# A change to a kernel

A Trainium2 kernel in Tile. Each change is traced through the code before it is run; then its result is given, and at the end why.

## The inputs

From the reference program:

~~~python
D_MODEL = 2048
BATCH = 1
SEQ = 512
DEPTH = 1
N_MIXERS = 4
D_FF = 4 * D_MODEL
NORM_EPS = 1e-6
FNET_GROUPS = 8
FNET_GC = D_MODEL // FNET_GROUPS
CONV_WIDTH = 31
GRID_W = 64
NA_HEADS = 16
NA_HEAD_DIM = D_MODEL // NA_HEADS
NA_WIN_H = 8
NA_WIN_W = 16
NA_QCOLS = 16
NA_KBAND = 2 * NA_WIN_W
S5_GC = 16
S5_GROUPS = D_MODEL // S5_GC
S5_STATE = 64
kernel_name = "hybrid_fnet_conformer_natten_s5_encoder"
~~~

The reference program's inputs, by name, type and shape:

~~~text
x: float32 [1, 512, 2048]
mix_norm: float32 [1, 2048]
fnet_w: float32 [1, 2048, 2048]
fnet_b: float32 [1, 2048]
conv_w_in: float32 [0, 2048, 4096]
conv_b_in: float32 [0, 4096]
conv_w_dw: float32 [0, 31, 2048]
conv_b_dw: float32 [0, 2048]
conv_ln_g: float32 [0, 2048]
conv_ln_b: float32 [0, 2048]
conv_w_out: float32 [0, 2048, 2048]
conv_b_out: float32 [0, 2048]
na_w_qkv: float32 [0, 2048, 6144]
na_q_gain: float32 [0, 128]
na_k_gain: float32 [0, 128]
na_rpb: float32 [0, 16, 15, 31]
na_w_o: float32 [0, 2048, 2048]
s5_w_in: float32 [0, 2048, 2048]
s5_a_re: float32 [0, 2, 128, 64]
s5_a_im: float32 [0, 2, 128, 64]
s5_log_dt: float32 [0, 2, 128]
s5_b_re: float32 [0, 2, 128, 64, 16]
s5_b_im: float32 [0, 2, 128, 64, 16]
s5_c_re: float32 [0, 2, 128, 16, 64]
s5_c_im: float32 [0, 2, 128, 16, 64]
s5_d: float32 [0, 128, 16]
s5_w_glu: float32 [0, 2048, 4096]
mlp_norm: float32 [1, 2048]
mlp_w1: float32 [1, 2048, 8192]
mlp_w2: float32 [1, 8192, 2048]
~~~

## The kernel

This version passes the check below.

~~~python
from contextlib import ExitStack
import numpy as np
import concourse.bass as bass
import concourse.tile as tile
from concourse import mybir
from concourse._compat import with_exitstack
F32 = mybir.dt.float32
F32R = mybir.dt.float32r
AF = mybir.ActivationFunctionType
ALU = mybir.AluOpType
P = 128
S = 512
D = 2048
DFF = 8192
G = 8
GC = D // G
EPS = 1e-6
NP = 258
NQ = 256
NT = P + 2 + P
NF = D // P
ZR = 40
AHEAD = 2
WARM = 10
WL0_AFTER = 11
FOLDS = (4, 5, 6, 7)
LOWS = (9, 9)
START = "zxc"
ADDED = (0, 1, 2)
SUM_AT = 5
HIGH0 = (6, 7)
SPLIT_WX = 11
X_COLS = 3
X_SPLIT = 5
HIGH1 = 2
LOW1 = (3, 3)
RAW_V = (0, 2, 4)
ORDERED = (mybir.EngineType.PE, mybir.EngineType.Activation, mybir.EngineType.DVE, mybir.EngineType.Pool)
NU = 64
RUNS = [(1, 0, 1), (2, 0, 2), (3, 0, 3)] + [(p, 4 * j + p, 4) for j in range(3) for p in range(4)]
RUNS += [(0, 12, 4), (1, 13, 3), (2, 14, 2), (3, 15, 1)]
UNITS2 = [(i, p, q, q == at, q == at + n - 1) for i, (p, at, n) in enumerate(RUNS) for q in range(at, at + n)]
BLK = 7 * 256
T1, T3, B11, T4, T2, B21, B22, B12 = range(8)
U1, U3, U2, U4, A11, A21, A22, A12 = range(8)
PRODUCTS2 = (("P1", 0, 0, A11), ("P2", 0, 1, A21), ("P4", 0, 2, U4), ("P6", 1, 2, U2), ("P7", 1, 0, U3), ("P5", 1, 3, U1), ("P3", 1, 1, A22))
PRODUCTS = (("P1", 0, 0, B11), ("P2", 0, 1, B21), ("P4", 0, 2, T4), ("P6", 1, 2, T2), ("P7", 1, 0, T3), ("P5", 1, 3, T1), ("P3", 1, 1, B22))
ROW_AT = [61, 62, 64, 65, 67, 68, 70, 72, *range(73, 120, 2)]
ASIDE_AT = (106, 110, 114, 118)
ORTHO = 1.0 / float(np.sqrt(S * GC))
_A = np.arange(128)
_B = np.r_[128, 255:128:-1]
_GROUPS = np.arange(G)[:, None] * GC
_COLS = (_GROUPS[:, :, None] + np.stack([_A, _B])[None]).ravel()
_HALF = np.arange(128)
_FIRST = np.r_[_HALF, 128, 256 - _HALF[1:]]
_ORDER = np.r_[_FIRST, S - _FIRST[1:], 256]
_C1 = [("cc", P + 1), ("ss", P - 1)]
_C2 = [("tab", 4 * NT), ("zq", 1), ("sx", 1)]
_C3 = [("ex", G * P)]
def _offsets(parts):
    off, at = {}, 0
    for name, n in parts:
        off[name] = at
        at += n
    return off, at
def _constants():
    c = np.arange(P)
    odd = (c % 2).astype(np.float64)
    cc = np.cos(2 * np.pi * ((c[:, None] * c[None, :]) % GC) / GC)
    cc[0] = 1 - odd
    cc[:, 0] = 1 - odd
    ss = np.sin(2 * np.pi * ((c[:, None] * c[None, :]) % GC) / GC)
    c1 = [cc, odd[:, None], ss[:, 1:]]
    kp = np.r_[_HALF, 128, 0]
    kq = np.r_[128, _HALF[1:]]
    tabs = []
    for t in range(4):
        n = _ORDER.reshape(2, P, 2)[t // 2, :, t % 2, None]
        tabs += [np.cos(2 * np.pi * ((n * kp) % S) / S) * ORTHO, np.sin(2 * np.pi * ((n * kq) % S) / S) * ORTHO]
    zq = np.ones((P, 1))
    zq[0] = 0.0
    sx = np.where((np.arange(P)[:, None] % 16) < G, 1.0, -1.0)
    c2 = [*tabs, zq, sx]
    ex = np.zeros((P, G, P))
    for g in range(G):
        ex[g, g] = odd
        ex[32 + g, g] = odd
    c3 = [ex.reshape(P, G * P)]
    return [np.concatenate(v, 1).astype(np.float32) for v in ([np.eye(P)], c1, c2, c3)]
@with_exitstack
def fnet_mlp_kernel(ctx: ExitStack, tc, xt, xz, g2t, bt, wl, wx, w1, w2, c0, c1, c2, c3, act_d, acc_d, out):
    nc = tc.nc
    small = ctx.enter_context(tc.tile_pool(name="small", bufs=1))
    wraw = ctx.enter_context(tc.tile_pool(name="wraw", bufs=2))
    wspl = ctx.enter_context(tc.tile_pool(name="wspl", bufs=2))
    tmp = ctx.enter_context(tc.tile_pool(name="tmp", bufs=1))
    mix = ctx.enter_context(tc.tile_pool(name="mix", bufs=2))
    ps = ctx.enter_context(tc.tile_pool(name="ps", bufs=8, space=bass.MemoryType.PSUM))
    keep = ctx.enter_context(tc.tile_pool(name="keep", bufs=1))
    def f32(t):
        return t.bitcast(F32)
    def bank():
        return ps.tile([P, 512], F32, name="ps")
    def load_w(src):
        raw = wraw.tile([P, D], F32, name="raw", tag="raw")
        nc.sync.dma_start(out=raw, in_=src)
        return raw
    def w_tiles():
        hi = wspl.tile([P, D], F32R, name="w_hi", tag="w_hi")
        lo = wspl.tile([P, D], F32R, name="w_lo", tag="w_lo")
        return hi, lo
    def split_w(raw, hi=None, lo=None):
        if hi is None:
            hi, lo = w_tiles()
        nc.scalar.copy(out=hi, in_=raw)
        nc.vector.tensor_tensor(out=lo, in0=raw, in1=f32(hi), op=ALU.subtract)
        return hi, lo
    def mm3(out_ps, l_hi, l_lo, r_hi, r_lo, start, stop):
        nc.tensor.matmul(out_ps, l_hi, r_hi, start=start, stop=False)
        nc.tensor.matmul(out_ps, l_hi, r_lo, start=False, stop=False)
        nc.tensor.matmul(out_ps, l_lo, r_hi, start=False, stop=stop)
    def rsqrt(v, r, y, t):
        nc.scalar.activation(out=t, in_=v, func=AF.Sqrt)
        nc.vector.reciprocal(out=y, in_=t)
        nc.vector.tensor_tensor(out=t, in0=y, in1=y, op=ALU.mult)
        nc.vector.tensor_tensor(out=t, in0=t, in1=v, op=ALU.mult)
        nc.vector.tensor_scalar(out=t, in0=t, scalar1=-0.5, scalar2=1.5, op0=ALU.mult, op1=ALU.add)
        nc.vector.tensor_tensor(out=r, in0=y, in1=t, op=ALU.mult)
        return r
    def in_program_order(first):
        info = mybir.DependencyInfo(mybir.DependencyClass.NoSync, mybir.DependencyReason.DATA)
        ahead = {}
        for ins in nc.cur_bb.bb.instructions[first:]:
            if ins.engine in ORDERED:
                if ins.engine in ahead:
                    tc.add_manual_dep(ins, ahead[ins.engine], info, reason="program order")
                ahead[ins.engine] = ins.name
    start = len(nc.cur_bb.bb.instructions)
    warm = small.tile([P, 1], F32, name="warm")
    nc.vector.memset(warm, 1.0)
    nc.scalar.activation(out=warm, in_=warm, func=AF.Sqrt)
    all_ones = small.tile([P, P], F32, name="all_ones")
    nc.vector.memset(all_ones, 1.0)
    idle_ps = bank()
    for _ in range(WARM):
        nc.tensor.matmul(idle_ps[:, :P], all_ones, all_ones, start=True, stop=True)
    sums = tmp.tile([P, D], F32, name="sums", tag="sums")
    c0_sb = small.tile([P, P + NF], F32, name="c0_sb")
    g2_sb = small.tile([P, NF], F32, name="g2_sb")
    b_sb = small.tile([P, NF], F32, name="b_sb")
    blk_a = ctx.enter_context(tc.tile_pool(name="blk_a", bufs=3, side="right"))
    def columns(n):
        t = blk_a.tile([P, 3602], F32R, name="cols", tag="blk_a")
        at = 0
        def take(w):
            nonlocal at
            at += w
            return t[:, at - w:at]
        return take
    take = [columns(i) for i in range(3)]
    p_hi = [take[0](NP) for g in range(G)]
    p_lo = [take[1](NP) for g in range(G)]
    qs = [take[g // 5](NQ) for g in range(15)] + [take[2](NQ)]
    q_hi, q_lo = qs[:G], qs[G:]
    xs = take[0](NP)
    wxs = take[2](D)
    ph = tc.alloc_tile_pool(name="ph", bufs=1, side="right")
    ph2 = tc.alloc_tile_pool(name="ph2", bufs=2, side="right")
    o1, n1 = _offsets(_C1)
    o2, n2 = _offsets(_C2)
    o3, n3 = _offsets(_C3)
    ident, g1_sb = c0_sb[:, :P], c0_sb[:, P:]
    c1_sb = ph.tile([P, n1], F32, name="c1_sb")
    c2_sb = ph.tile([P, n2], F32, name="c2_sb")
    ex_r = ph.tile([P, G * P], F32R, name="ex_r")
    x3 = [keep.tile([P, 3, S], F32, name="x3", tag="x3", bufs=5) for _ in range(5)]
    x1 = [x3[f // 3][:, f % 3] for f in range(NF - 1)] + [keep.tile([P, S], F32, name="x15", tag="x15")]
    xz_sb = ph.tile([P, 2 * S + 2], F32, name="xz_sb")
    z8 = ph.tile([P, S], F32R, name="z8")
    wx_raw = ph.tile([P, 256], F32, name="wx_raw")
    wx_hi = ph.tile([P, 256], F32R, name="wx_hi")
    wx_lo = ph.tile([P, 256], F32R, name="wx_lo")
    early_raw = []
    nc.sync.dma_start(out=c0_sb, in_=c0)
    nc.scalar.dma_start(out=x1[1], in_=xt[P:2 * P, :])
    for what in START:
        if what == "x":
            nc.sync.dma_start(out=x1[0], in_=xt[0:P, :])
        elif what == "z":
            nc.scalar.dma_start(out=xz_sb[0:ZR], in_=xz)
        elif what == "c":
            nc.sync.dma_start(out=c1_sb, in_=c1)
    for f in range(2, NF):
        nc.sync.dma_start(out=x1[f], in_=xt[f * P:(f + 1) * P, :])
        if f == WL0_AFTER:
            early_raw.append(load_w(wl[0]))
    nc.vector.memset(f32(ex_r), 0.0)
    nc.vector.memset(f32(z8), 0.0)
    nc.gpsimd.memset(f32(wxs), 0.0)
    nc.gpsimd.dma_start(out=ex_r[0:ZR], in_=c3[0:ZR, o3["ex"]:o3["ex"] + G * P])
    for t in [*p_hi, *p_lo, xs]:
        nc.gpsimd.memset(f32(t)[:, 257:NP], 0.0)
    nc.sync.dma_start(out=c2_sb, in_=c2)
    nc.sync.dma_start(out=wx_raw, in_=wx.rearrange("r (b c) -> (r b) c", b=8))
    early_raw.append(load_w(wl[1]))
    ccx = c1_sb[:, o1["cc"]:o1["cc"] + P + 1]
    ssx = c1_sb[:, o1["ss"]:o1["ss"] + P - 1]
    tab = c2_sb[:, o2["tab"]:o2["tab"] + 4 * NT]
    zq = c2_sb[:, o2["zq"]:o2["zq"] + 1]
    sx = c2_sb[:, o2["sx"]:o2["sx"] + 1]
    def chunk(v, t):
        return v.rearrange("p (h k q) -> p h q k", h=2, q=2)[:, t // 2, t % 2]
    H = D // 2
    raw = ph.tile([P, G, 4, 256], F32, name="raw")
    ms = ph.tile([P, 4, G], F32, name="ms")
    ones = ph.tile([P, 2], F32, name="ones")
    nc.vector.memset(ones, 1.0)
    nc.vector.memset(ms, 0.0)
    quads = [wspl.tile([P, D], F32, name=f"sq{i}", tag=("w_hi", "w_lo")[i]) for i in range(2)]
    added = [quads[i // 4][:, i % 4 * S:(i % 4 + 1) * S] for i in range(8)]
    def add_squares(g):
        if g in ADDED:
            i = 2 * ADDED.index(g)
            for k in (0, 1):
                if i + k:
                    nc.vector.tensor_tensor(out=added[0], in0=added[0], in1=added[i + k], op=ALU.add)
    def square_sums():
        vp = bank()[:, :8]
        for t in range(4):
            nc.tensor.matmul(vp[:, 2 * t:2 * t + 2], chunk(added[0], t), ones, start=True, stop=True)
        nc.vector.tensor_copy(out=ms[:, :, ADDED[0]], in_=vp.rearrange("p (t k) -> p t k", k=2)[:, :, 0])
    def transposes(g):
        if g in ADDED:
            return None
        tp = [bank(), bank()]
        for i in range(2):
            for t in range(4):
                o = (t % 2) * 256 + i * P
                nc.tensor.transpose(out=tp[t // 2][:, o:o + P], in_=chunk(x1[2 * g + i], t), identity=ident)
        return tp
    def squares(g, tp):
        if g in ADDED:
            i = 2 * ADDED.index(g)
            for k in (0, 1):
                nc.scalar.activation(out=added[i + k], in_=x1[2 * g + k], func=AF.Square)
            return
        for t in range(4):
            v = tp[t // 2][:, t % 2 * 256:t % 2 * 256 + 256]
            nc.scalar.activation(out=v, in_=v, func=AF.Square, accum_out=ms[:, t, g:g + 1])
    def fold_channels(g):
        xa, xb = x1[2 * g], x1[2 * g + 1]
        s = ph2.tile([P, S], F32, name="s", tag="s")
        ee = ph2.tile([P, S], F32, name="ee")
        oo = ph2.tile([P, S], F32, name="oo")
        ga = g1_sb[:, 2 * g:2 * g + 1]
        nc.scalar.mul(out=s, in_=xb, mul=g1_sb[:, 2 * g + 1:2 * g + 2])
        nc.vector.scalar_tensor_tensor(out=oo, in0=xa, scalar=ga, in1=s, op0=ALU.mult, op1=ALU.subtract)
        zeros = zero_rows() if g == 0 else iter([])
        next(zeros, None)
        nc.vector.scalar_tensor_tensor(out=ee, in0=xa, scalar=ga, in1=s, op0=ALU.mult, op1=ALU.add)
        next(zeros, None)
        return ee, oo
    def zero_rows():
        z0, z1 = xz_sb[0:ZR, 0:S], xz_sb[0:ZR, S:2 * S]
        nc.scalar.mul(out=z1, in_=z1, mul=xz_sb[0:ZR, 2 * S + 1:2 * S + 2])
        nc.vector.scalar_tensor_tensor(
            out=z0, in0=z0, scalar=xz_sb[0:ZR, 2 * S:2 * S + 1], in1=z1, op0=ALU.mult, op1=ALU.subtract
        )
        yield
        nc.scalar.copy(out=z8[0:ZR], in_=z0)
        nc.vector.tensor_tensor(out=z8[32:ZR], in0=z0[32:ZR], in1=f32(z8)[32:ZR], op=ALU.subtract)
        yield
    def channel_dft(g, ee, oo):
        banks = [bank(), bank()]
        for t in range(4):
            o = (t % 2) * 256 + P + 1
            nc.tensor.matmul(banks[t // 2][:, o:o + P - 1], chunk(oo, t), ssx, start=True, stop=True)
        yield
        for t in range(4):
            o = (t % 2) * 256
            pb = banks[t // 2]
            nc.tensor.matmul(pb[:, o:o + P + 1], chunk(ee, t), ccx, start=True, stop=False)
            nc.tensor.matmul(pb[:, o:o + P], chunk(z8, t), ex_r[:, g * P:(g + 1) * P], start=False, stop=True)
        yield banks
    def keep_raw(g, banks):
        for h in range(2):
            copy = nc.vector.tensor_copy if h == 0 and g in RAW_V else nc.scalar.copy
            copy(out=raw[:, g, 2 * h:2 * h + 2], in_=banks[h].rearrange("p (t k) -> p t k", t=2))
    def split_wx():
        nc.scalar.copy(out=wx_hi, in_=wx_raw)
        nc.vector.tensor_tensor(out=wx_lo, in0=wx_raw, in1=f32(wx_hi), op=ALU.subtract)
        for o, part in ((0, wx_hi), (32, wx_hi), (64, wx_lo)):
            nc.gpsimd.dma_start(out=wxs[o:o + 2 * G].rearrange("r (b c) -> r b c", b=8), in_=part)
    def scale_tables():
        mv = ph.tile([P, 4], F32, name="mv")
        nc.vector.reduce_sum(out=mv, in_=ms, axis=mybir.AxisListType.X)
        nc.vector.tensor_scalar(out=mv, in0=mv, scalar1=1.0 / D, scalar2=EPS, op0=ALU.mult, op1=ALU.add)
        r1 = rsqrt(mv, *(ph.tile([P, 4], F32, name=f"{v}1") for v in ("r", "y", "t")))
        for t in (1, 0, 2, 3):
            ts = tab[:, t * NT:(t + 1) * NT]
            if t % 3:
                nc.vector.tensor_scalar(out=ts, in0=ts, scalar1=r1[:, t:t + 1], scalar2=None, op0=ALU.mult)
            else:
                nc.scalar.mul(out=ts, in_=ts, mul=r1[:, t:t + 1])
    def parity_products(lhs, lo, width):
        bk = bank()
        outs = bk[:, 0:width], bk[:, width:2 * width]
        for odd in (1, 0):
            for t in (odd, 3 - odd):
                nc.tensor.matmul(outs[odd], lhs(t), tab[:, t * NT + lo:t * NT + lo + width], start=t < 2, stop=t >= 2)
        return outs
    def cos_columns(even, odd, tag="ee"):
        full = ph2.tile([P, NP], F32, name="full", tag=tag)
        nc.vector.tensor_tensor(out=full[:, 0:P], in0=even[:, 0:P], in1=odd[:, 0:P], op=ALU.add)
        nc.vector.tensor_tensor(out=full[:, P + 1:256], in0=even[:, 1:P], in1=odd[:, 1:P], op=ALU.subtract)
        nc.vector.tensor_tensor(
            out=full[:, P:257:P], in0=even[:, P:P + 2], in1=odd[:, P:P + 2], op=ALU.subtract
        )
        return full[:, :257]
    def sin_columns(even, odd):
        full = ph2.tile([P, NP], F32, name="full", tag="oo")
        nc.vector.tensor_tensor(out=full[:, 0:P], in0=odd, in1=even, op=ALU.add)
        nc.vector.tensor_tensor(out=full[:, P:256], in0=odd, in1=even, op=ALU.subtract)
        return full[:, :256]
    def odd_columns(odd_ps):
        odd = ph2.tile([P, P + 2], F32, name="odd", tag="odd", bufs=4)[:, :odd_ps.shape[1]]
        nc.scalar.copy(out=odd, in_=odd_ps)
        return odd
    def position_dft(g):
        cp = parity_products(lambda t: raw[:, g, t, 0:P], 0, P + 2)
        sp = parity_products(lambda t: raw[:, g, t, P:], P + 2, P)
        return cp, sp
    def position_columns(cp, sp):
        c_odd, s_odd = odd_columns(cp[1]), odd_columns(sp[1])
        return cos_columns(cp[0], c_odd), sin_columns(sp[0], s_odd)
    def position_split(g, fp, fq):
        nc.scalar.copy(out=p_hi[g][:, :257], in_=fp)
        nc.scalar.mul(out=q_hi[g], in_=fq, mul=zq)
        nc.vector.tensor_tensor(out=p_lo[g][:, :257], in0=fp, in1=f32(p_hi[g])[:, :257], op=ALU.subtract)
        nc.vector.scalar_tensor_tensor(out=q_lo[g], in0=fq, scalar=zq, in1=f32(q_hi[g]), op0=ALU.mult, op1=ALU.subtract)
    def fold_parts(raw_w, n):
        fw = sums[:, n % 2 * H:(n % 2 + 1) * H]
        nc.vector.tensor_tensor(out=fw, in0=raw_w[:, :H], in1=raw_w[:, H:], op=ALU.add)
        yield
        nc.vector.tensor_tensor(out=raw_w[:, :H], in0=raw_w[:, :H], in1=raw_w[:, H:], op=ALU.subtract)
        yield fw, raw_w[:, :H]
    def fold(f):
        if f < NF:
            return list(fold_parts(load_w(wl[f]), f))[1]
        return None
    def split_high(hi, src, parts=(0, 1)):
        w = src[0].shape[1]
        for i in parts:
            nc.scalar.copy(out=hi[:, i * w:(i + 1) * w], in_=src[i])
    def split_low(src, hi, lo, i):
        w = src[0].shape[1]
        cs = slice(i * w, (i + 1) * w)
        nc.vector.tensor_tensor(out=lo[:, cs], in0=src[i], in1=f32(hi[:, cs]), op=ALU.subtract)
    channels = {}
    pending = {}
    folded = {}
    w_split = {}
    folds = [fold_parts(v, n) for n, v in enumerate(early_raw)]
    def fold_step(i):
        v = next(folds[i // 2])
        if i % 2:
            folded[i // 2] = v
    def fillers(g):
        if g == SPLIT_WX:
            split_wx()
        for i in range(4):
            if g == FOLDS[i]:
                fold_step(i)
        if g == HIGH0[0]:
            w_split[0] = w_tiles()
        for i in range(2):
            if g == HIGH0[i]:
                split_high(w_split[0][0], folded[0], (i,))
        for i in range(2):
            if g == LOWS[i]:
                split_low(folded[0], *w_split[0], i)
    channels[0] = fold_channels(0)
    tps = {0: transposes(0)}
    dft0 = channel_dft(0, *channels.pop(0))
    next(dft0)
    tps[1] = transposes(1)
    for g in range(G):
        if g and g + 1 < G:
            tps[g + 1] = transposes(g + 1)
        if g + 1 < G:
            channels[g + 1] = fold_channels(g + 1)
        squares(g, tps.pop(g))
        if g == G - 1:
            scale_tables()
        if g >= AHEAD:
            keep_raw(g - AHEAD, pending.pop(g - AHEAD))
        add_squares(g)
        if g == SUM_AT and ADDED:
            square_sums()
        *_, pending[g] = dft0 if g == 0 else channel_dft(g, *channels.pop(g))
        fillers(g)
    fillers(8)
    for g in sorted(pending)[:-1]:
        keep_raw(g, pending.pop(g))
    fillers(9)
    banks_f = (bank(), bank())
    def linear_p(f, gs, mp):
        hi, lo = w_split[f]
        for g in gs:
            cs = slice(g * P, (g + 1) * P)
            mm3(mp[:, :NP], hi[:, cs], lo[:, cs], p_hi[g], p_lo[g], g == 0, False)
    def linear_x(f, mp):
        nc.tensor.matmul(mp[:, :NP], wxs[:, f * P:(f + 1) * P], xs, start=False, stop=True)
    def linear_q(f, gs, mq):
        hi, lo = w_split[f]
        for g in gs:
            cs = slice(H + g * P, H + (g + 1) * P)
            mm3(mq[:, :NQ], hi[:, cs], lo[:, cs], q_hi[g], q_lo[g], g == 0, g == G - 1)
    mp, mq = banks_f
    xcol = ph.tile([P, 4, 16, G], F32, name="xcol")
    src = raw[:, :, :, P].rearrange("p g t -> p t g").unsqueeze(2)
    pend = {g: position_dft(g) for g in range(2)}
    cols = {}
    for g in range(G + 1):
        if g < G:
            cols[g] = position_columns(*pend.pop(g))
        if g == 0:
            keep_raw(G - 1, pending.pop(G - 1))
            nc.vector.tensor_copy(out=xcol, in_=src.broadcast_to([P, 4, 16, G]))
        fillers(g + 10)
        if g == HIGH1:
            w_split[1] = w_tiles()
            split_high(w_split[1][0], folded[1], (0,))
        if g == HIGH1 + 1:
            split_high(w_split[1][0], folded[1], (1,))
        for i in range(2):
            if g == LOW1[i]:
                split_low(folded[1], *w_split[1], i)
        if g:
            position_split(g - 1, *cols.pop(g - 1))
        if g == X_COLS:
            full = cos_columns(even, odd_columns(odd), "s")
        if g == X_SPLIT:
            nc.scalar.mul(out=xs[:, :257], in_=full, mul=sx)
            nc.vector.scalar_tensor_tensor(
                out=xs[32:64, :257], in0=full[32:64], scalar=sx[32:64], in1=f32(xs)[32:64, :257], op0=ALU.mult, op1=ALU.subtract
            )
        if g + 2 < G:
            pend[g + 2] = position_dft(g + 2)
        if g == 0:
            even, odd = parity_products(lambda t: xcol[:, t].rearrange("p a b -> p (a b)"), 0, P + 2)
        if g:
            linear_p(0, [g - 1], mp)
            linear_q(0, [g - 1], mq)
        if g == G:
            linear_x(0, mp)
    nc.sync.dma_start(out=g2_sb, in_=g2t)
    nc.sync.dma_start(out=b_sb, in_=bt)
    ph2.release()
    ph.release()
    blk_b = ctx.enter_context(tc.tile_pool(name="blk_b", bufs=5, side="right"))
    def block(i):
        return (blk_a if i % 8 < 3 else blk_b).tile(
            [P, 2 * BLK], F32R, name="blk", tag="blk_a" if i % 8 < 3 else "blk_b"
        )
    total = bank()
    pairs = [None] * 8
    sq = [None] * NF
    def square(f):
        if f % 4 == 0:
            tile4 = mix.tile([P, 4, S], F32, name="sq", tag="mix")
            sq[f:f + 4] = [tile4[:, i] for i in range(4)]
        nc.scalar.activation(out=sq[f], in_=x1[f], func=AF.Square)
    def add_square(f):
        for t in range(4):
            nc.tensor.matmul(
                total[:, 2 * t:2 * t + 2], sq[f][:, t * P:(t + 1) * P], all_ones[:, :2],
                start=f == 0 and t == 0, stop=f == NF - 1 and t == 3, skip_group_check=True,
            )
    def split_pos(f):
        if f % 2 == 0:
            pairs[f // 2] = block(f // 2 + 3)
        o = (B21 if f % 2 else B11) * 256
        hi, lo = (pairs[f // 2][:, k * BLK + o:k * BLK + o + S] for k in range(2))
        nc.scalar.mul(out=hi, in_=x1[f], mul=g2_sb[:, f:f + 1])
        yield
        nc.vector.scalar_tensor_tensor(out=lo, in0=x1[f], scalar=g2_sb[:, f:f + 1], in1=f32(hi), op0=ALU.mult, op1=ALU.subtract)
        yield
    def sub(out, a, b):
        return nc.vector.tensor_tensor(out=out, in0=a, in1=b, op=ALU.subtract)
    def add(out, a, b):
        return nc.vector.tensor_tensor(out=out, in0=a, in1=b, op=ALU.add)
    def combined(t):
        return t[:, :6].rearrange("p (a b) k -> p a (b k)", a=2)[:, :, :S]
    def make_pair(i):
        t = mix.tile([P, 8, 256], F32, name="halves", tag="mix")
        for f in (2 * i, 2 * i + 1):
            to = t[:, B21:B22 + 1] if f % 2 else t[:, B11:B12 + 1:B12 - B11]
            nc.scalar.mul(out=to, in_=x1[f].rearrange("p (t k) -> p t k", t=2), mul=g2_sb[:, f:f + 1])
        sub(t[:, T1:T3 + 1], t[:, B12].unsqueeze(1).broadcast_to([P, 2, 256]), t[:, B11:B22 + 1:B22 - B11])
        sub(t[:, T2], t[:, B11], t[:, T3])
        sub(t[:, T4], t[:, B21], t[:, T2])
        hi, lo = (combined(pairs[i][:, k * BLK:(k + 1) * BLK].rearrange("p (s k) -> p s k", k=256)) for k in range(2))
        yield
        nc.scalar.copy(out=hi, in_=combined(t))
        yield
        sub(lo, combined(t), f32(hi))
        yield
    def evacuate(f, mp, mq):
        bf = b_sb[:, f:f + 1]
        xx = x1[f]
        both = bass.AP(tensor=mp.tensor, offset=mp.offset, ap=[mp.ap[0], (1, 2), (1, 256)])
        xv = xx.rearrange("p (t k) -> p t k", t=2)
        yield nc.vector.scalar_tensor_tensor(out=xv, in0=both, scalar=bf, in1=xv, op0=ALU.add, op1=ALU.add)
        yield nc.vector.tensor_tensor(out=xx[:, 1:256], in0=xx[:, 1:256], in1=mq[:, 1:256], op=ALU.subtract)
        yield nc.vector.tensor_tensor(out=xx[:, 256:511], in0=xx[:, 256:511], in1=mq[:, 1:256], op=ALU.add)
    raws = {}
    quads_of = {}
    def load_unit(n):
        if n < 2 * NU:
            raws[n] = load_w(w1[n] if n < NU else w2[n - NU])
    def high_part(n):
        if 4 <= n < 2 * NU:
            quads_of[n] = [keep.tile([P, 3, S], F32R, name="a_hi", tag="x3", bufs=5)], []
            nc.scalar.copy(out=quads_of[n][0][0], in_=raws[n].rearrange("p (s k) -> p s k", s=4)[:, :3])
    def prepare(n):
        if n >= 2 * NU:
            return
        if n < 4:
            quads_of[n] = split_w(raws.pop(n))
            return
        r = raws.pop(n).rearrange("p (s k) -> p s k", s=4)
        hi, lo = quads_of[n]
        lo.append(keep.tile([P, 3, S], F32R, name="a_lo", tag="x3", bufs=5))
        hi.append(wspl.tile([P, 4, S], F32R, name="b_hi", tag="w_hi"))
        lo.append(wspl.tile([P, 4, S], F32R, name="b_lo", tag="w_lo"))
        outer, inner = slice(0, 4, 3), slice(1, 3)
        sub(lo[0], r[:, :3], f32(hi[0]))
        sub(r[:, 0], r[:, 3], r[:, 0])
        add(r[:, 3], r[:, 3], r[:, 2])
        nc.scalar.copy(out=hi[1][:, outer], in_=r[:, outer])
        add(r[:, 2], r[:, 0], r[:, 2])
        sub(r[:, 1], r[:, 1], r[:, 2])
        nc.scalar.copy(out=hi[1][:, inner], in_=r[:, inner])
        yield
        for part in (outer, inner):
            sub(lo[1][:, part], r[:, part], f32(hi[1])[:, part])
        yield
    def multiply_plain(n, banks):
        hi, lo = quads_of.pop(n)
        for i, parts in enumerate(((0, 1), (3, 2))):
            for v in range(2):
                if n == 0:
                    banks[i, v] = bank()
                for k in range(2):
                    for j, part in enumerate(parts):
                        o = part * S + (2 * k + v) * P
                        b = pairs[2 * n + k]
                        at = (B21 if j else B11) * 256
                        mm3(
                            banks[i, v], hi[:, o:o + P], lo[:, o:o + P], b[:, at:at + S], b[:, BLK + at:BLK + at + S],
                            n == 0 and k == 0 and j == 0, n == 3 and k == 1 and j == 1,
                        )
    def multiply(n, banks, blocks, products, opening, closing):
        hi, lo = quads_of.pop(n)
        for name, part, slot, mov in products:
            if opening:
                banks[name] = bank()
            for v in range(2):
                out_ps = banks[name][:, v * 256:(v + 1) * 256]
                for k, b in enumerate(blocks):
                    cs = slice((2 * k + v) * P, (2 * k + v + 1) * P)
                    w_hi, w_lo = hi[part][:, slot, cs], lo[part][:, slot, cs]
                    m_hi, m_lo = b[:, mov * 256:(mov + 1) * 256], b[:, BLK + mov * 256:BLK + (mov + 1) * 256]
                    first, end = opening and v == 0 and k == 0, closing and v == 1 and k == 1
                    for i, (w, m) in enumerate(((w_hi, m_hi), (w_hi, m_lo), (w_lo, m_hi))):
                        nc.tensor.matmul(
                            out_ps, w, m, start=first and i == 0, stop=end and i == 2, skip_group_check=True
                        )
    def first_copy(banks, act):
        nc.scalar.copy(out=act[:, 0], in_=banks["P1"])
    def gather(banks, act):
        c11, c21, c22, c12 = (act[:, i] for i in range(4))
        add(c12, banks["P6"], c11)
        add(c11, banks["P2"], c11)
        add(c22, banks["P7"], c12)
        add(c21, banks["P4"], c22)
        add(c12, banks["P5"], c12)
        add(c22, banks["P5"], c22)
        add(c12, banks["P3"], c12)
    def gather_plain(banks, act, r2):
        for i in range(2):
            for v in range(2):
                o = v * 256
                to = act[:, 1:3, o:o + 256] if i else act[:, 0:4:3, o:o + 256]
                two = [t.rearrange("p (t k) -> p t k", t=2) for t in (banks[i, v], r2)]
                nc.vector.scalar_tensor_tensor(out=to, in0=two[0], scalar=0.0, in1=two[1], op0=ALU.max, op1=ALU.mult)
    def activate(p, act, r2):
        for h in range(2 if p else 0):
            v = act[:, 2 * h:2 * h + 2].rearrange("p s (t k) -> p (s t) k", t=2)
            rr = r2[:, h * 256:(h + 1) * 256].unsqueeze(1).broadcast_to([P, 4, 256])
            nc.vector.scalar_tensor_tensor(out=v, in0=v, scalar=0.0, in1=rr, op0=ALU.max, op1=ALU.mult)
        nc.scalar.activation(out=act, in_=act, func=AF.Square)
        for v in range(2):
            to = act_d[2 * p + v].rearrange("q (s k) -> q s k", s=4)
            nc.scalar.dma_start(out=to, in_=act[:, :, v * 256:(v + 1) * 256])
    folded[2] = fold(2)
    for f in range(NF):
        if f:
            mp, mq = bank(), bank()
            gs = range(G)
            linear_p(f, gs, mp)
            linear_x(f, mp)
            linear_q(f, gs, mq)
        if f > 1:
            add_square(f - 2)
        n = f + 2
        if n < NF:
            w_split[n] = w_tiles()
            split_high(w_split[n][0], folded[n])
        if f == NF - 1:
            list(prepare(0))
        ev = evacuate(f, mp, mq)
        for i in range(2):
            next(ev)
            if n < NF:
                split_low(folded[n], *w_split[n], i)
        for _ in ev:
            pass
        pos = split_pos(f) if f < 10 else iter([])
        next(pos, None)
        square(f)
        p, h, v = f // 4, f % 4 // 2, f % 2
        to = out[p].rearrange("q (s v k) -> q s v k", s=4, v=2)[:, :, v]
        nc.sync.dma_start(out=to[:, 1:3] if h else to[:, 0:4:3], in_=x1[f].rearrange("q (t k) -> q t k", t=2))
        if f + 3 < NF:
            folded[f + 3] = fold(f + 3)
        next(pos, None)
        if f == NF - 3:
            load_unit(0)
            load_unit(1)
    add_square(NF - 2)
    add_square(NF - 1)
    load_unit(2)
    def norm_scale():
        v, r, y, t = (small.tile([P, 4], F32, name=f"n{i}") for i in range(4))
        nc.vector.tensor_scalar(
            out=v, in0=total[:, 0:8:2], scalar1=1.0 / D, scalar2=EPS, op0=ALU.mult, op1=ALU.add
        )
        rsqrt(v, r, y, t)
        wide = sums[:, :S]
        nc.scalar.copy(out=wide.rearrange("p (t k) -> p t k", t=4), in_=r.unsqueeze(2).broadcast_to([P, 4, P]))
        yield
        across = bank()
        for i in range(4):
            cs = slice(i * P, (i + 1) * P)
            nc.tensor.matmul(across[:, cs], wide[:, cs], ident, start=True, stop=True)
        r2 = keep.tile([P, S], F32, name="r2")
        nc.scalar.copy(out=r2, in_=across)
        yield r2
    rows = {}
    mixed = [None] * 32
    def load_row(k):
        rows[k] = tmp.tile([P, 8, 256], F32, name="row", tag="sums")
        nc.sync.dma_start(out=rows[k][:, A11:], in_=act_d[k].rearrange("q (s k) -> q s k", s=4))
    def make_row(k):
        t = rows.pop(k)
        sub(t[:, U1:U3 + 1], t[:, A12].unsqueeze(1).broadcast_to([P, 2, 256]), t[:, A11:A22 + 1:2])
        sub(t[:, U2], t[:, A11], t[:, U3])
        sub(t[:, U4], t[:, A21], t[:, U2])
        mixed[k] = block(k + 11)
        hi, lo = (mixed[k][:, i * BLK:(i + 1) * BLK] for i in range(2))
        src = t[:, :A12].rearrange("p s k -> p (s k)")
        nc.scalar.copy(out=hi, in_=src)
        yield
        sub(lo, src, f32(hi))
        yield
    KEPT = (("P1", "P4", "P7", "P6"), ("P2", "P5", "P3"))
    def parts_of(p):
        yield acc_d[p][:, :4 * S]
        yield acc_d[p][:, 4 * S:]
    def put_aside(p, banks, anew):
        tiles = [mix.tile([P, 4, S], F32, name="aside", tag="mix") for _ in KEPT]
        for at, (name, *_) in enumerate(PRODUCTS2):
            if at == 4:
                yield
            for t, names in zip(tiles, KEPT):
                if name in names:
                    nc.scalar.copy(out=t[:, names.index(name)], in_=banks[name])
        for t, names, to in zip(tiles, KEPT, parts_of(p)):
            src = t[:, :len(names)].rearrange("p s k -> p (s k)")
            if anew:
                nc.gpsimd.dma_start(out=to, in_=src)
            else:
                nc.gpsimd.dma_start(out=to, in_=src, accum_op=ALU.add)
        yield
    def load_aside(p):
        tiles = [mix.tile([P, 4, S], F32, name="aside", tag="mix") for _ in KEPT]
        for t, names, src in zip(tiles, KEPT, parts_of(p)):
            nc.sync.dma_start(out=t[:, :len(names)].rearrange("p s k -> p (s k)"), in_=src)
        return tiles
    def add_out(p, t, pieces=((0, 4),)):
        for a, b in pieces:
            src = t[:, a:b].rearrange("p s k -> p (s k)")
            nc.gpsimd.dma_start(out=out[p][:, a * S:b * S], in_=src, accum_op=ALU.add)
    def gather_aside(p, tiles):
        (c11, c21, c22, c12), (b2, b5, b3) = ([t[:, i] for i in range(len(names))] for t, names in zip(tiles, KEPT))
        add(c12, c12, c11)
        add(c11, c11, b2)
        add(c22, c22, c12)
        add(c21, c21, c22)
        add(c12, c12, b5)
        add(c22, c22, b5)
        add(c12, c12, b3)
        add_out(p, tiles[0])
    banks, act = {}, None
    done = None
    norm = norm_scale()
    makes = {ROW_AT[k]: k for k in range(32)}
    asides = {}
    aside = iter([])
    for n in range(2 * NU):
        p, u = divmod(n, 4)
        if n:
            load_unit(n + 2)
        unit = prepare(n + 1)
        next(unit, None)
        if n >= NU:
            i, p, q, opening, closing = UNITS2[n - NU]
            final = i >= len(RUNS) - 4
            multiply(n, banks, mixed[2 * q:2 * q + 2], PRODUCTS2, opening, closing)
        else:
            opening, closing, final = u == 0, u == 3, p > 0
            if p:
                multiply(n, banks, pairs[2 * u:2 * u + 2], PRODUCTS, opening, closing)
            else:
                multiply_plain(n, banks)
        row = make_row(makes[n]) if n in makes else iter([])
        next(row, None)
        next(unit, None)
        next(row, None)
        next(aside, None)
        if n + 1 == ROW_AT[0]:
            load_row(0)
        if n in makes and makes[n] < 31:
            load_row(makes[n] + 1)
        if closing and final:
            act = mix.tile([P, 4, S], F32, name="act", tag="mix")
            first_copy(banks, act)
        high_part(n + 2)
        if n < 2:
            for f in ((10, 11), (12, 13, 14, 15))[n]:
                list(split_pos(f))
        if n == 0:
            next(norm)
        if n == 1:
            r2 = next(norm)
        if n < 4:
            for _ in zip(make_pair(2 * n), make_pair(2 * n + 1)):
                pass
        if n <= NU and u == 0 and done:
            activate(*done, r2)
            done = None
        if closing and n < NU:
            if p:
                gather(banks, act)
            else:
                act = mix.tile([P, 4, S], F32, name="act", tag="mix")
                gather_plain(banks, act, r2)
            done = p, act
        elif closing and final:
            gather(banks, act)
            add_out(p, act, ((0, 2), (2, 3), (3, 4)) if n == 2 * NU - 1 else ((0, 4),))
        elif closing:
            aside = put_aside(p, dict(banks), i < 4)
            next(aside)
        if n in ASIDE_AT:
            asides[n + 2] = ASIDE_AT.index(n), load_aside(ASIDE_AT.index(n))
        if n in asides:
            gather_aside(*asides.pop(n))
    in_program_order(start)
def _quads(w):
    q = w.reshape(4, 2, 2, P, 16, 2, 2, P).transpose(4, 0, 3, 5, 2, 1, 6, 7)
    q = np.stack([q[:, :, :, 0, 0], q[:, :, :, 0, 1], q[:, :, :, 1, 1], q[:, :, :, 1, 0]], 3)
    return q.reshape(NU, P, D)
def _quads2(w):
    q = w.reshape(16, 2, 2, P, 4, 2, 2, P).transpose(0, 4, 3, 5, 1, 2, 6, 7)
    q = np.stack([q[:, :, :, 0, 0], q[:, :, :, 0, 1], q[:, :, :, 1, 1], q[:, :, :, 1, 0]], 3)
    return q.reshape(16, 4, P, D)[[u[2] for u in UNITS2], [u[1] for u in UNITS2]]
def assemble(res):
    c = res.reshape(4, P, 4, 2, 256)
    full = np.empty((S, D), np.float32)
    rows = np.stack([np.stack([c[:, :, 0], c[:, :, 3]], 3), np.stack([c[:, :, 1], c[:, :, 2]], 3)], 1)
    full[np.ix_(_ORDER, _COLS)] = rows.transpose(0, 1, 3, 2, 4, 5).reshape(D, S).T
    return full
def kernel(**inputs):
    import concourse.bacc as bacc
    from concourse.bass_utils import run_bass_kernel_spmd
    x = np.asarray(inputs["x"])[0]
    wf = np.asarray(inputs["fnet_w"])[0][:, _COLS]
    w1 = np.asarray(inputs["mlp_w1"])[0][_COLS]
    w2 = np.asarray(inputs["mlp_w2"])[0][:, _COLS]
    g1 = np.asarray(inputs["mix_norm"])[0]
    xt = x.T[:, _ORDER]
    wf4 = wf.reshape(G, GC, NF, P)
    c0, c1, c2, c3 = _constants()
    xz = np.zeros((ZR, 2 * S + 2), x.dtype)
    for o in (0, 32):
        xz[o:o + G] = np.concatenate([xt[0::GC], xt[128::GC], g1[0::GC, None], g1[128::GC, None]], 1)
    arrays = {
        "xt": xt[_COLS],
        "xz": xz,
        "g2t": np.asarray(inputs["mlp_norm"])[0][_COLS].reshape(NF, P).T,
        "bt": np.asarray(inputs["fnet_b"])[0][_COLS].reshape(NF, P).T,
        "wl": np.stack([wf4[:, _A], wf4[:, _B]]).transpose(3, 2, 0, 1, 4).reshape(NF, P, D),
        "wx": np.concatenate([wf[0::GC], wf[128::GC]]),
        "w1": _quads(w1),
        "w2": _quads2(w2),
        "c0": np.concatenate([c0, g1[_COLS].reshape(NF, P).T], 1),
        "c1": c1,
        "c2": c2,
        "c3": c3,
    }
    arrays = {f"in_{k}": np.ascontiguousarray(v) for k, v in arrays.items()}
    nc = bacc.Bacc("TRN2", target_bir_lowering=False, num_devices=1, dynamic_dma_scratch_size=4096)
    args = [
        nc.dram_tensor(k, v.shape, mybir.dt.from_np(v.dtype), kind="ExternalInput").ap()
        for k, v in arrays.items()
    ]
    args.append(nc.dram_tensor("act_d", (32, P, D // 2), F32).ap())
    args.append(nc.dram_tensor("acc_d", (4, P, 7 * S), F32).ap())
    args.append(nc.dram_tensor("out_0", (4, P, D), F32, kind="ExternalOutput").ap())
    with tile.TileContext(nc) as tc:
        fnet_mlp_kernel(tc, *args)
    res = run_bass_kernel_spmd(nc, [arrays], core_ids=[0]).results[0]["out_0"]
    return assemble(res)[None]
~~~

## The check

Each version is built for the chip and then run in the instruction-level simulator with its race detector on. The run must end, and the outputs must be finite and agree with the reference within bounds. A version can fail by a data race, a semaphore race, a deadlock, NaN or inf, wrong values, a read of memory that it has not written, or a refusal by the build. The simulator fills memory that was never written with NaN and refuses most reads of bytes that still belong to an earlier tile. Tile gives a tile its slot at its first write; tiles of one tag take their slots in the order in which the code first writes them, while other ready work may be reordered; a deadlock over slots is found when the kernel is built.

## Change 1, to the kernel above

~~~diff
--- before.py
+++ after.py
@@ -640,8 +640,6 @@
         if f == NF - 3:
             load_unit(0)
             load_unit(1)
-    add_square(NF - 2)
-    add_square(NF - 1)
     load_unit(2)
     def norm_scale():
         v, r, y, t = (small.tile([P, 4], F32, name=f"n{i}") for i in range(4))
@@ -656,6 +654,7 @@
         for i in range(4):
             cs = slice(i * P, (i + 1) * P)
             nc.tensor.matmul(across[:, cs], wide[:, cs], ident, start=True, stop=True)
+        yield
         r2 = keep.tile([P, S], F32, name="r2")
         nc.scalar.copy(out=r2, in_=across)
         yield r2
@@ -732,10 +731,15 @@
             multiply(n, banks, mixed[2 * q:2 * q + 2], PRODUCTS2, opening, closing)
         else:
             opening, closing, final = u == 0, u == 3, p > 0
+            if n == 2:
+                next(norm)
             if p:
                 multiply(n, banks, pairs[2 * u:2 * u + 2], PRODUCTS, opening, closing)
             else:
                 multiply_plain(n, banks)
+            if n == 0:
+                add_square(NF - 2)
+                add_square(NF - 1)
         row = make_row(makes[n]) if n in makes else iter([])
         next(row, None)
         next(unit, None)
@@ -748,17 +752,20 @@
         if closing and final:
             act = mix.tile([P, 4, S], F32, name="act", tag="mix")
             first_copy(banks, act)
-        high_part(n + 2)
         if n < 2:
             for f in ((10, 11), (12, 13, 14, 15))[n]:
                 list(split_pos(f))
-        if n == 0:
+        if n == 1:
             next(norm)
-        if n == 1:
-            r2 = next(norm)
-        if n < 4:
+        if n < 3:
             for _ in zip(make_pair(2 * n), make_pair(2 * n + 1)):
                 pass
+        if n == 4:
+            list(make_pair(6))
+            list(make_pair(7))
+        high_part(n + 2)
+        if n == 2:
+            r2 = next(norm)
         if n <= NU and u == 0 and done:
             activate(*done, r2)
             done = None
~~~

### Trace

1. The diff in order.
   - `add_square(NF - 2)` and `add_square(NF - 1)` leave the spot before `load_unit(2)`. They touch bank `total` and the last "mix" square tile.
   - `norm_scale` gains a bare `yield` between the four `across` matmuls and the `r2` tile. It touches one "ps" bank and tag r2.
   - At n=2 `next(norm)` is called before `multiply_plain`.
   - At n=0 the two `add_square` calls follow `multiply_plain`.
   - `high_part(n + 2)` moves below the pair building. It touches tag "x3", 5 slots.
   - The first `next(norm)` moves from n=0 to n=1. The `r2` assignment moves from n=1 to n=2.
   - Pairs 6 and 7 are built at n=4, one after the other, instead of interleaved at n=3. They touch tag "mix", 2 slots.

2. The generator count. `norm_scale` now yields after `wide`, after the `across` matmuls, and with `r2`. The calls are: n=1 after the `split_pos` loop, n=2 before the multiply, n=2 after `high_part(4)`. Three calls meet three yields, so `r2` receives the tile. Its first reader is `gather_plain(banks, act, r2)` at n=3 (u=3, closing, p=0), and the next is `activate` at n=4. The name is bound in time.

3. Is `total` complete when it is read? The group opens at f=0, t=0. Squares 0 to 13 are added inside the f loop, because `add_square(f - 2)` runs up to f=15. Squares 14 and 15 follow at n=0, the last with `stop=True`. The reader `in0=total[:, 0:8:2]` now comes at n=1. All sixteen additions precede it, and Tile makes the cross-engine wait. Matmuls into other banks between them do not clear its bits: the Trainium skill's PSUM page puts a `first_mm` clear within one 2 KiB bank and the written quadrants, and live tiles never share a bank.

4. PSUM slots, 8 of them. At n=0: `total`, mp and mq of f=15 (already read by `evacuate` on DVE), and the 4 plain banks, at most 7. At n=2: 4 plain banks plus `across`; `total` was last read at n=1. At n=4 seven product banks open; the plain banks had their last read at n=3 in `gather_plain`, and `across` at n=2 in the scalar copy. PE at n=4 waits only on instructions that come earlier in each engine's order. No cycle appears.

5. The "mix" slots at n=0. The live square tiles are those of f=8..11 and f=12..15. `make_pair(0)` can take the first, whose last read was `add_square(11)` at f=13. `make_pair(1)` needs the second, last read by `add_square(15)`. Could Activation wait for PE while PE waits for Activation? PE first runs `multiply_plain(0)`, which needs `quads_of[0]` from `list(prepare(0))` at f=15 and pairs 0 and 1 from f=0..3. These are all earlier on Activation and DVE. The additions read squares 14 and 15, also earlier. They are emitted before the `make_pair` block of n=0, so this wait runs forwards only.

6. The "mix" slots at n=3 and n=4. Halves 4 and 5 are built at n=2 and released after their `sub(lo, ...)`. At n=3 `act` takes one slot and holds it until the DMAs of `activate` at n=4. At n=4 `list(make_pair(6))` takes the other. Must `make_pair(7)` then wait for `act`, whose release comes later in Activation order? With strict rotation through the slots it would. Tile instead takes a slot from the free pool; the long life of `total` beside 26 later mp and mq banks in 8 slots cannot work under rotation either. Since `list` finishes pair 6 first, its last access is the DVE subtraction into `lo`, emitted before the first write of pair 7. Pair 7 reuses that slot while `act` stays untouched. An interleaved `zip` would need three slots, but this code does not interleave here.

7. Are pairs 6 and 7 written too late or too early? `split_pos` puts B11 and B12 in columns 512..1023 (slots 2 and 3) and B21, B22 in slots 5 and 6. `combined` writes slots 0, 1, 3, 4, so it overwrites the temporary B12. The plain reader of pairs 6 and 7 is `multiply_plain(3)`, before n=4. The first reader of the new form is `multiply(7, ...)` with `pairs[6:8]`. At n=4 the multiply reads pairs 0 and 1, at n=5 pairs 2 and 3, at n=6 pairs 4 and 5. Those are built at n=0, 1 and 2, each after its own plain multiply. The write falls between n=3 and n=7.

8. The source x1 of the late pairs shares tag "x3" with the weight quads. The five initial tiles hold f=0-2, 3-5, 6-8, 9-11 and 12-14; f=15 has its own tag. The new writes are:
   - n=2: a_hi of 4, emitted now after pairs 4 and 5.
   - n=3: a_lo of 4 in `prepare(4)`, then a_hi of 5.
   - n=4: a_lo of 5 in `prepare(5)`, before the pair building.
   - n=4: a_hi of 6 in `high_part(6)`.
   
   The first four need the tiles of f=0..11. Pairs 0 to 5 were built by n=2, so all four are free. The fifth needs the tile of f=12-14, whose last compute readers are pairs 6 and 7 at n=4. In the changed text `list(make_pair(7))` stands above `high_part(n + 2)`, so the Activation copy into a_hi of 6 follows the readers. In the old position it would have stood in front of them and closed a loop; the move removes that. The `out` DMAs of x1 depend only on `evacuate`.

9. Other effects of moving `high_part`. It fills `quads_of[n + 2]`, used by `prepare` in the next iteration: `quads_of[5]` is set at n=3 and read at n=4. `raws[n + 2]` is loaded at the top of iteration n and popped one iteration later, so the copy still has its source. For n=0 and 1 the guard `4 <= n` makes it empty.

10. `wide` lies in `sums`. The last fold in it is consumed by f=13, and `load_row(0)` comes at n=60. Writing it at n=1 and reading it on PE at n=2 stays inside that interval. The four `across` matmuls fill all 512 columns before the `r2` copy. Operands, engines and tile sizes are unchanged, so no new space or legality question arises.

11. Weighing. The riskiest new access is the first write of pair 7's halves while `act` holds the other "mix" slot; the sequential `list(make_pair(6))` closes it. Next is a_hi of 6 over x1[12..14], closed by the position of `high_part(n + 2)` after the pairs. The sums, group flags and names hold on every schedule traced. The forecast is a pass.

Verdict before the run: it passes the check (chance of passing: 93 in 100).

### Result

The version passed the check. It also gave the right result on a Trainium2 chip.

## Why change 1 passed

A near version deadlocked:

~~~text
DeadlockException: Deadlock detected!
Tile halves_2269 (needed by I-2270, InstActivation from kernel.py::500) is waiting for a slot of tag 'mix' of pool 'mix' (bufs=2); all of that tag's slots are held by act_2153, halves_2263.
Tile raw_2384 (needed by I-2385, InstDMACopy from kernel.py::107) is waiting for a slot of tag 'raw' (without tag= or offset=, a tile's tag is its name) of pool 'wraw' (bufs=2); all of that tag's slots are held by raw_2158, raw_2284.
If the tiles on a line above must be live at the same time, raise bufs= for their tag or give some of them another tag.
  line 839, in kernel: with tile.TileContext(nc) as tc:
~~~

From that version to this one:

~~~diff
--- before.py
+++ after.py
@@ -758,8 +758,10 @@
         if n == 1:
             next(norm)
-        if n in (0, 1, 2, 4):
-            first = 2 * min(n, 3)
-            for _ in zip(make_pair(first), make_pair(first + 1)):
+        if n < 3:
+            for _ in zip(make_pair(2 * n), make_pair(2 * n + 1)):
                 pass
+        if n == 4:
+            list(make_pair(6))
+            list(make_pair(7))
         high_part(n + 2)
         if n == 2:
~~~

The tightest place is tag "mix", two slots, at n=4. At n=3 `gather_plain` fills `act`, and it stays live until `activate(*done, r2)` and its DMAs, which come after the pair building at n=4. One slot is left for two `halves` tiles.

`list(make_pair(6))` runs to its last `sub(lo, combined(t), f32(hi))` before `list(make_pair(7))` writes its tile, so pair 7 takes the slot that pair 6 gives back.

The near version used `for _ in zip(make_pair(first), make_pair(first + 1))` at n=4. There pair 7's first `nc.scalar.mul` stands before pair 6's `nc.scalar.copy(out=hi, ...)` and final `sub`. `in_program_order` keeps that order per engine. The message agrees: halves_2269 waits, with act_2153 and halves_2263 holding both slots. Pair 6's release and the squaring of `act` both lie behind the blocked Activation instruction.

The waiting raw_2384 is likely a knock-on, since the later reads that would free its tag lie behind the same stop.

The rule, two slots per tag and a slot kept until the last access, comes from the code's `bufs=2` and the message.

The trace in hindsight. The forecast was right. Step 6 decided it: `act` keeps one slot, the serial `list` calls need only one more, and "An interleaved `zip` would need three slots", which the near version's message confirms. Two side claims are false, though neither touches the verdict. Step 2 names `activate` at n=4 as the next reader of `r2`, but there p is 0 and `for h in range(2 if p else 0)` runs no pass, so the next read of `r2` comes at n=8. Step 8 says that a_hi of 6 needs the tile of f=12-14 and that the old position of `high_part` would close a loop. The pass settles step 6's doubt about strict rotation through the slots, and step 4's PSUM count as far as the build is concerned. That loop over tag "x3" does not follow from the code: with the free pool of step 6, a_hi of 6 can also take a slot of unit 4, whose last reader is `multiply(4, ...)`, earlier in the program than either position of the call. The old position was not run: the near version already had the call below the pairs.

To carry over. When work that fills temporary tiles moves past the first write of a long-lived tile of the same tag, count the live tiles at the new place. Include those that an interleaving `zip` keeps open together while program order is pinned.
